# A change to a kernel

A Trainium2 kernel in raw Bass. Each change is traced through the code before it is run; then its result is given, and at the end why.

## The inputs

From the reference program:

~~~python
D_MODEL = 1024
BATCH = 1
SEQ = 1024
DEPTH = 1
GRID_W = 64
NA_HEAD_DIM = 64
NA_WIDTH = D_MODEL // 2
NA_HEADS = NA_WIDTH // NA_HEAD_DIM
NA_WIN_ROWS = 8
NA_WIN_COLS = 16
LRU_WIDTH = D_MODEL // 2
LRU_BLOCKS = 8
LRU_BLOCK_W = LRU_WIDTH // LRU_BLOCKS
LRU_C = 8.0
CONV_W = 4
FNET_WIDTH = D_MODEL // 2
FNET_GROUPS = 4
FNET_GROUP_W = FNET_WIDTH // FNET_GROUPS
N_BRANCH = 3
IN_COLS = 3 * NA_WIDTH + 2 * LRU_WIDTH + FNET_WIDTH
N_EXPERTS = 32
N_EXPERT_GROUPS = 8
EXPERTS_PER_GROUP = N_EXPERTS // N_EXPERT_GROUPS
TOP_K = 2
D_EXPERT = D_MODEL // 2
MOE_BLOCK = 128
EPS = 1e-6
kernel_name = "hybrid_na_rglru_fnet_moe_encoder"
_drawn_inputs = setup_inputs
def setup_inputs(seed: int = 0) -> dict:
    key = jax.random.key(seed)
    ks = jax.random.split(key, 32)
    L, D = DEPTH, D_MODEL
    f32 = jnp.float32
    def nrm(k, shape, fan_in, s=1.0):
        return jax.random.normal(k, shape, f32) * (s * fan_in ** -0.5)
    def small(k, shape, s=0.02):
        return jax.random.normal(k, shape, f32) * s
    u_lam = jax.random.uniform(ks[16], (L, 2, LRU_WIDTH), f32, minval=0.9, maxval=0.999)
    a_lam = u_lam ** (1.0 / LRU_C)
    lru_lambda = jnp.log(a_lam) - jnp.log1p(-a_lam)
    return {
        "x": jax.random.normal(ks[0], (BATCH, SEQ, D), f32),
        "c": jax.random.normal(ks[1], (BATCH, D), f32),
        "ada_w": nrm(ks[2], (L, D, 6 * D), D, 0.5),
        "ada_b": small(ks[3], (L, 6 * D)),
        "norm_mix_g": 1.0 + small(ks[4], (L, D), 0.05),
        "norm_ffn_g": 1.0 + small(ks[5], (L, D), 0.05),
        "w_in": nrm(ks[6], (L, D, IN_COLS), D),
        "w_branch_gate": nrm(ks[7], (L, D, N_BRANCH * D), D),
        "b_branch_gate": small(ks[8], (L, N_BRANCH * D)),
        "na_rpb": small(ks[9], (L, NA_HEADS, 2 * NA_WIN_ROWS - 1, 2 * NA_WIN_COLS - 1), 0.1),
        "lru_conv_w": nrm(ks[10], (L, CONV_W, LRU_WIDTH), CONV_W),
        "lru_conv_b": small(ks[11], (L, LRU_WIDTH)),
        "lru_w_r": nrm(ks[12], (L, 2, LRU_BLOCKS, LRU_BLOCK_W, LRU_BLOCK_W), LRU_BLOCK_W),
        "lru_b_r": small(ks[13], (L, 2, LRU_WIDTH)),
        "lru_w_i": nrm(ks[14], (L, 2, LRU_BLOCKS, LRU_BLOCK_W, LRU_BLOCK_W), LRU_BLOCK_W),
        "lru_b_i": small(ks[15], (L, 2, LRU_WIDTH)),
        "lru_lambda": lru_lambda,
        "w_proj_na": nrm(ks[17], (L, NA_WIDTH, D), NA_WIDTH),
        "w_proj_lru": nrm(ks[18], (L, LRU_WIDTH, D), LRU_WIDTH),
        "w_proj_fnet": nrm(ks[19], (L, FNET_WIDTH, D), FNET_WIDTH),
        "w_out": nrm(ks[20], (L, D, D), D),
        "w_router": nrm(ks[21], (D, N_EXPERTS), D),
        "router_bias": small(ks[22], (N_EXPERTS,), 0.01),
        "w_exp_gate": nrm(ks[23], (L, N_EXPERTS, D, D_EXPERT), D),
        "w_exp_up": nrm(ks[24], (L, N_EXPERTS, D, D_EXPERT), D),
        "w_exp_down": nrm(ks[25], (L, N_EXPERTS, D_EXPERT, D), D_EXPERT),
        "final_g": 1.0 + small(ks[26], (D,), 0.05),
    }
def setup_inputs(seed=0):
    import zlib
    import numpy as np
    out = dict(_drawn_inputs(seed))
    spreads = {}
    factors = {'b_branch_gate': 5.615, 'na_rpb': 7.632, 'lru_b_r': 29.321, 'lru_b_i': 8.0}
    for name, (base, spread) in spreads.items():
        noise = np.random.default_rng([zlib.crc32(name.encode()), seed]).standard_normal(out[name].shape)
        drawn = base * np.exp(spread * noise) if base else spread * noise
        out[name] = __import__('jax').numpy.asarray(drawn.astype(out[name].dtype))
    for name, factor in factors.items():
        out[name] = (out[name] * factor).astype(out[name].dtype)
    return out
~~~

## The kernel

This version passes the check below. Parts that the changes do not touch are left out, as marked.

~~~python
import concourse.bass as bass
from concourse import mybir
from contextlib import ExitStack
import numpy as np
D = 1024
T = 1024
P = 128
TT = T // P
KC = D // P
HALF = 512
GRID_W, ROWS = 64, 16
DH = 64
# ... lines 13 to 21 left out
CBLK = GRID_W // QC
# ... lines 23 to 25 left out
KINDS = 3
SETS = ROWS // QR * KINDS
# ... lines 28 to 30 left out
BC = BW // P
GROUPS = 4
NE, NG, EPG = 32, 8, 4
FE = 512
FC = FE // P
CAP = 32
SHIFT = 5
PAIR = 2 * CAP
NPAIR = 2048 // PAIR + NE
LIST = 2 * NPAIR + 2
RING = 10
QT = D // 4
EPS = 1e-6
NEG = -1e30
YBUF = 4
QUAD = 32
class Chain:
    def __init__(self, eng, sem):
        self.eng, self.sem, self.n, self.dyn = eng, sem, 0, None
    def mark(self, ins):
        ins.then_inc(self.sem, 1)
        self.n += 1
    def sync(self):
        self.eng.wait_ge(self.sem, self.n if self.dyn is None else self.dyn + self.n)
# ... lines 55 to 58 left out
        self.base, self.per, self.dyn = self.n, per, turn * per
# ... lines 60 to 77 left out
def build(nc, x, c, ada_w, ada_b, norm_mix_g, norm_ffn_g, w_in, w_branch_gate, b_branch_gate,
# ... lines 79 to 82 left out
    f32, f32r, i32, bf16 = mybir.dt.float32, mybir.dt.float32r, mybir.dt.int32, mybir.dt.bfloat16
    ALU, ACT, AX = mybir.AluOpType, mybir.ActivationFunctionType, mybir.AxisListType
    ADD, SUB, MUL = ALU.add, ALU.subtract, ALU.mult
    ctx = ExitStack()
    with ctx:
        ctx.enter_context(nc.allow_non_contiguous_dma("small parameter vectors are laid channel-major"))
        base = (nc.sbuf_base + 63) // 64 * 64
        def at(name, kb, shape, dt=f32):
            return nc.alloc_sbuf_tensor_at(name, shape, dt, offset=base + int(kb * 1024))
        def sem(name):
            return ctx.enter_context(nc.semaphore(name))
        xn = at("xn", 96, [P, TT, D])
        ada = [at(f"ada{i}", kb, [P, KC // 2, D]) for i, kb in enumerate((128, 144, 80))]
# ... lines 96 to 101 left out
        u_full = [at(f"u_full{i}", kb, [P, HALF]) for i, kb in enumerate((64, 66, 76, 78))]
# ... lines 103 to 126 left out
        t_a, t_b, t_c, t_d = (at(f"t_{n}", 64 + 4 * i, [P, T]) for i, n in enumerate("abcd"))
# ... lines 128 to 138 left out
        br_hi = [at(f"br_hi{i}", kb, [P, BC, T], f32r) for i, kb in enumerate((64, 112, 96))]
# ... lines 140 to 156 left out
        wr = at("wr", 202, [P, KC, NE])
        w_exp = [at(f"w_exp{r}", kb, [P, KC * FE]) for r, kb in enumerate((128, 144, 160, 80, 96, 112, 32, 48, 64, 176))]
        xg = [at(f"xg{h}", 192 + h, [P, QT]) for h in range(2)]
        xT = [at(f"xT{h}", 194 + h, [P, 2, P]) for h in range(2)]
# ... lines 161 to 167 stand in the diff
        gffn_b = at("gffn_b", 180, [P, D])
        fing = at("fing", 184, [P, D])
        res = [at(f"res{i}", 112 + 4 * i, [P, D]) for i in range(2)]
        junk2 = at("junk2", 120, [P, D])
        NM = ["score", "sel", "hit", "wgt", "rank", "slot", "ta", "tb"]
        dd = {n: at("r_" + n, 176 + i, [P, TT, NE]) for i, n in enumerate(NM)}
# ... lines 174 to 176 left out
        before = at("before", 186, [P, P])
        rbias = at("rbias", 186.5, [P, NE])
        cnt = at("cnt", 186.75, [P, 4, NE + 1])
        pairt = at("pairt", 187.5, [P, 8, TT, NG])
        slot_f = at("slot_f", 189.5, [P, 2, TT])
        slot_t = at("slot_t", 189.75, [P, 2, TT], i32)
# ... lines 183 to 188 stand in the diff
            for s in shape[1:]:
                n *= s
            t = at(name, cur[0], shape, dt)
            cur[0] += (n * 4 + 31) // 32 * 32 / 1024
            assert base + cur[0] * 1024 <= nc.sbuf_usable_end, name
            return t
        ident = small("ident", [P, P])
        cvec = small("cvec", [P, KC])
        cact = small("cact", [P, KC])
        ms = small("ms", [P, TT])
        rstd = small("rstd", [P, TT])
        mod_b = small("mod_b", [P, 2, KC])
        norm_g = small("norm_g", [P, KC])
        modv = small("modv", [P, 2, KC])
        u_scale = small("u_scale", [P, KC])
        nmax = small("nmax", [P, 2, 2])
        rsum = small("rsum", [P, 2, 2])
        rinv = small("rinv", [P, 2, 2])
        rowmask = small("rowmask", [P, 2, 2 * KR])
        conv_w = small("conv_w", [P, 4, BC])
        conv_b = small("conv_b", [P, BC])
        lru_b = small("lru_b", [P, 4, BC])
        lam = small("lam", [P, 2, BC])
        lam_t = small("lam_t", [P, 4, 2, BC])
        decay = small("decay", [P, 2, BC])
        decay2 = small("decay2", [P, 2, BC])
        ones_f = small("ones_f", [P, 1])
        bg = small("bg", [P, 3 * KC])
        ms2 = small("ms2", [P, TT])
        rstd2 = small("rstd2", [P, TT])
        tok_cur = small("tok_cur", [P, 2], i32)
        tok = small("tok", [P, TT], i32)
        quarter = small("quarter", [P, 1], i32)
        quarter_f = small("quarter_f", [P, 1])
# ... lines 223 to 235 stand in the diff
        ld_const, ld_small = sem("ld_const"), sem("ld_small")
        ld_x = [sem(f"ld_x{t}") for t in range(TT)]
        ld_ada = [sem(f"ld_ada{i}") for i in range(3)]
        ada_used = sem("ada_used")
# ... lines 240 to 256 left out
        pr_ps, gated = sem("pr_ps"), sem("gated")
        ld_wo = [sem(f"ld_wo{h}") for h in range(2)]
        wo_hi_ready, wo_ready, m_hi_ready, m_ready = (sem(n) for n in ("wo_hi_ready", "wo_ready", "m_hi_ready", "m_ready"))
        ld_gmix = sem("ld_gmix")
# ... lines 261 to 269 stand in the diff
        ld_xg, gu_ps, y_ps, st_y = ([sem(f"e_{n}{h}") for h in range(2)] for n in ("ld_xg", "gu_ps", "y_ps", "st_y"))
        xg_ps, xT_ready, silu_ready, act_ready, ht_ps, actT_ready, y_evac = (
            sem("e_" + n) for n in ("xg_ps", "xT", "silu", "act", "ht_ps", "actT", "y_evac"))
# ... lines 273 to 293 left out
        FILL = [[(kind, hp + 1) for kind in (V, K, Q)] for hp in range(PAIRS - 1)] + [[(YR, ch) for ch in range(1, BC)]]
# ... lines 295 to 298 left out
        XBANK = [4, 7, 0, 1]
        MM = 24
        HF = [slice(0, HALF), slice(HALF, T)]
        SHARE = 2 * MM * PER // UNITS
        SBANK, TBANK, YBANK = (0, 2), (3, 4), 7
# ... lines 304 to 314 left out
        def hold(eng):
            eng.sem_inc(held, 1)
        block = ctx.enter_context(nc.Block())
        @block.sync
        def _(sp):
            def load_job(k, kind, ch):
                if k >= 2:
                    sp.wait_ge(w_split, k - 1)
                cols = slice(kind * BW + ch * P, kind * BW + (ch + 1) * P)
# ... lines 324 to 345 left out
            src = bass.AP(d_rpb, 0, [[PADR * PADC, HEADS], [1, QC], [1, run]])
            sp.dma_start(skew[:].rearrange("p a b -> p (a b)")[:, 0:run], src).then_inc(ld_skew, 16)
            def store_table():
                sp.wait_ge(table_set, 1)
                for kind in range(KINDS):
                    dst = bass.AP(d_table, kind * QC * PADR * KW, [[KINDS * QC * PADR * KW, HEADS], [PADR * KW, QC], [1, PADR * KW]])
                    sp.dma_start(dst, table[:, kind].rearrange("p a b -> p (a b)")).then_inc(st_table, 16)
            def load_bias(n):
                if n >= 3:
                    sp.wait_ge(s_biased, 2 * (last_unit(n - 3) + 1))
                hp, half, kind = n // SETS, n // KINDS % 2, n % KINDS
                for side in range(2):
                    first = (((2 * hp + side) * KINDS + kind) * QC * PADR + 4 * (1 - half)) * KW
# ... lines 359 to 361 left out
            for g, w in enumerate((lru_w_r, lru_w_i)):
# ... lines 363 to 401 left out
            for b in range(3):
# ... lines 403 to 405 left out
                with sp.Fori(0, KC // 2) as two:
                    for s in range(2):
# ... lines 408 to 411 left out
                        sp.dma_start(w_raw[0][:], w_bg_v[:, :, bass.ds(dc * P + BRANCH[b], P)]).then_inc(ld_w[s], 16)
# ... lines 413 to 415 left out
                        sp.dma_start(w_pr[:], proj_v[b][:, :, bass.ds(dc * P, P)]).then_inc(ld_pr, 16)
# ... lines 417 to 427 left out
            wr_g, wr_vg = wr[:].rearrange("p c (g e) -> p c g e", e=EPG), wr_v.rearrange("p c (g e) -> p c g e", e=EPG)
            for g in range(NG):
# ... lines 430 to 433 left out
            for t in range(TT):
                if t == TT - 1:
                    sp.wait_ge(mo_ps, 2 * TT)
                    sp.dma_start(before[:], k_before).then_inc(ld_rt, 16)
                    for g in range(NG):
                        src = router_bias[EPG * group_at(g):EPG * group_at(g) + EPG].partition_broadcast(P)
                        sp.dma_start(rbias[:, EPG * g:EPG * (g + 1)], src).then_inc(ld_rt, 16)
# ... lines 441 to 443 left out
                sp.dma_start(u2_d[:, t, :], u2[:, t, :]).then_inc(st_u2, 16)
            for w in "gud":
                load_expert(1, w)
            sp.wait_ge(st_u2, 16 * TT)
# ... lines 448 to 457 stand in the diff
                sp.wait_ge(y_ps[1] if m % 3 == 2 else gu_ps[1], used[m // 3 + 1])
            for m in range(RING - 1, 3 * NE):
                if m >= RING:
# ... lines 461 to 471 left out
            sp.wait_ge(st_u2, 16 * TT)
        @block.gpsimd
        def _(pool):
            ch = Chain(pool, ch_pool)
            pool.sem_inc(pr_split, 1)
            for dst, src in [(conv_w[:, j, :], chunked(lru_conv_w[0, j])) for j in range(4)] + [
                    (conv_b[:], chunked(lru_conv_b[0])), (bg[:], chunked(b_branch_gate[0]))] + [
# ... lines 479 to 487 stand in the diff
                if wait_half is not None:
                    pool.wait_ge(job_half, wait_half)
                hold(pool)
                raw = w_raw[par] if raw is None else raw
                ch(pool.tensor_copy(w_hi[par][:], raw[:]))
                pool.tensor_tensor(w_lo[par][:], raw[:], w_hi[par][:].bitcast(f32), SUB).then_inc(w_split, 1)
# ... lines 494 to 499 left out
            for n in range(1, 2 * KC, 2):
                kc, th = n % KC, n // KC
                pool.wait_ge(u_hi_ready, n + 1)
                pool.tensor_tensor(u_lo[:, kc, HF[th]], u_full[n % 4][:], u_hi[:, kc, HF[th]].bitcast(f32), SUB).then_inc(u_lo_odd, 1)
            def build_table():
                pool.wait_ge(ld_skew, 32)
                pool.wait_ge(xt_ps, 2 * KC)
                for kind in range(KINDS):
                    c0 = QC - 8 * kind
                    mask = colmask[:, kind, :].unsqueeze(1).to_broadcast([P, PADR, KW])
                    ins = pool.tensor_tensor(table[:, kind], skew[:, :, c0:c0 + KW], mask, ADD)
                    if kind == KINDS - 1:
                        ins.then_inc(table_set, 1)
                    else:
                        ch.mark(ins)
            def mask_bias(n):
                pool.wait_ge(ld_bias[n % 3], 32 * (n // 3 + 1))
                b3 = bias[:, n % 3].rearrange("p h (r c) -> p (h r) c", c=KW)
                rows = rowmask[:, n // KINDS % 2, :].unsqueeze(2).to_broadcast([P, 2 * KR, KW])
# ... lines 519 to 524 left out
            for h in range(2):
                rows = d_y[NE * PAIR + spare * h:NE * PAIR + spare * (h + 1), :].rearrange("(p k) (a n) -> p (k a) n", p=P, n=2 * P)
                pool.dma_start(rows, zero_row[:].unsqueeze(1).to_broadcast([P, spare * D // P // (2 * P), 2 * P])).then_inc(st_y[h], 16)
# ... lines 528 to 553 left out
            for b in range(3):
                with pool.Fori(0, KC // 2) as two:
                    ch.enter(two, 4)
                    for s in range(2):
# ... lines 558 to 562 left out
                        hold(pool)
                        ch(pool.tensor_copy(w_pr_hi[s][:], w_pr[:]))
                        pool.tensor_tensor(w_pr_lo[s][:], w_pr[:], w_pr_hi[s][:].bitcast(f32), SUB).then_inc(pr_split, 1)
                    ch.leave(KC // 2)
# ... lines 567 to 578 stand in the diff
            def gather_rows(h):
                pool.indirect_dma_start(out=xg[h][:], out_offset=None, in_=u2_rows,
                                        in_offset=bass.IndirectOffsetOnAxis(ap=tok_cur[:, h:h + 1], axis=0)).then_inc(ld_xg[h], 16)
            pool.tensor_copy(tok_cur[:], tokl[:, 0:2]).then_inc(tok_ready, 1)
            pool.wait_ge(tok_ready, 1)
            for h in range(2):
                gather_rows(h)
            def next_gathers(p):
# ... lines 587 to 589 left out
                pool.tensor_copy(tok_cur[:], tokl[:, bass.ds(p * 2, 2)]).then_inc(tok_ready, 1)
                pool.wait_ge(tok_ready, p + 1)
# ... lines 592 to 595 left out
            def store_outputs(p):
                for h in range(2):
                    pool.wait_ge(y_evac, p * 2 + (h + 2))
                    hold(pool)
                    rows = d_y[bass.ds(p * PAIR + (h * CAP - PAIR), CAP), :].rearrange("t (n m) -> n t m", n=4)
# ... lines 601 to 609 left out
            for t in range(TT):
                if t >= YBUF:
                    pool.wait_ge(fin_ready_x, t - YBUF + 1)
                for k, y in enumerate((y0, y1)):
                    pool.indirect_dma_start(out=y[t % YBUF][:], out_offset=None, in_=d_y,
                                            in_offset=bass.IndirectOffsetOnAxis(ap=pair_s[:, k, t:t + 1], axis=0)).then_inc(ld_y[t % YBUF], 16)
        @block.tensor
        def _(pe):
            for s_, n_ in ((pr_ps, PR_PRIME), (acc_ps, 1), (gu_ps[1], 1), (y_ps[1], 1), (xg_ps, 1), (ht_ps, 1)):
                pe.sem_inc(s_, n_)
            def mod_vector(v):
                for h in range(2):
                    b = 2 * v + h
                    pe.wait_ge(ld_ada[b % 3], 16 * (b // 3 + 1))
                    for i in range(KC // 2):
                        kc = h * (KC // 2) + i
                        for j in range(P // QUAD):
                            last = pe.matmul(ps[QUAD * j:QUAD * (j + 1), 2 * v, 0:2 * P], crep[:, kc, :],
                                             ada[b % 3][:, i, 2 * P * j:2 * P * (j + 1)], start=(kc == 0), stop=(kc == KC - 1))
                    last.then_inc(ada_used, 1)
            pe.wait_ge(crep_ready, 1)
            def x_features(n):
# ... lines 632 to 635 left out
                for i in range(4):
                    src = xn[:, 4 * th + i, :].rearrange("p (q c) -> p c q", c=KC)[:, kc, :]
                    last = pe.transpose(ps[:, XBANK[n % 4], i * P:(i + 1) * P], src, ident[:])
                last.then_inc(xt_ps, 1)
# ... lines 640 to 662 left out
            def transpose_v(g):
                for c in range(CBLK):
                    src = vT[:, c, 4 * g:4 * g + 4, :].rearrange("p r k -> p (r k)")
                    last = pe.transpose(ps[:, 1, c * P:(c + 1) * P], src, ident[:])
                last.then_inc(vt_ps, 1)
# ... lines 668 to 677 left out
            def lru_gates(cc, d):
# ... lines 679 to 684 left out
                for g in range(2):
                    for h in range(2):
                        last = pe.matmul(ps[:, 2 * g + h, :], bd[:, (2 * g + d) * BC + cc, :], xc[:, HF[h]], start=True, stop=True)
                last.then_inc(lru_ps, 1)
            def channel_dft(g, part):
# ... lines 690 to 697 left out
                for i in range(TT // 2):
                    t = part * (TT // 2) + i
                    last = pe.matmul(ps[:, (4, 7)[i // 2], (i % 2) * 2 * P:(i % 2 + 1) * 2 * P], lx[:, 2, g, t * P:(t + 1) * P], chan[:],
                                     start=True, stop=True)
                last.then_inc(z_ps, 1)
            def position_dft(g):
# ... lines 704 to 711 left out
                for t in range(TT // 2):
                    last = pe.matmul(ps[:, 7, 0:1], z[:, 0, t, 0:P], t_nyq[:, t:t + 1], start=(t == 0), stop=(t == TT // 2 - 1))
                last.then_inc(f_ps, 1)
# ... lines 715 to 726 left out
            def scores(u):
# ... lines 728 to 731 left out
                for h in range(2):
                    own = slice(DH * h, DH * (h + 1))
                    keys = cells(kT[own, hp % 2])[:, 4 * half:4 * half + KR, COL0[c]:COL0[c] + KW]
                    pe.matmul(ps[:, SBANK[h], 0:KEYS], qT[own, hp % 2, half, c, :], keys, start=True, stop=True).then_inc(s_ps, 1)
# ... lines 736 to 749 left out
            def pair(hp):
# ... lines 751 to 756 left out
                for r in range(UNITS):
# ... lines 758 to 762 left out
                    for h in range(2):
                        pe.wait_ge(p_ready, 2 * u + h + 1)
                        for i in range(KT):
                            last = pe.transpose(ps[:, TBANK[h], i * P:(i + 1) * P], prob[:, u % 2, h, i * P:(i + 1) * P], ident[:])
                        last.then_inc(pt_ps, 1)
# ... lines 768 to 771 left out
                    cols = slice(u % 2 * P, (u % 2 + 1) * P)
                    for i in range(KT):
                        for h in range(2):
                            own = slice(DH * h, DH * (h + 1))
                            last = pe.matmul(ps[own, YBANK, cols], vtok[:, hp % 2, (half + i) * CBLK + c, own], probT[:, h, i, :],
                                             start=(i == 0), stop=(i == KT - 1))
                    last.then_inc(o_ps, 1)
# ... lines 779 to 787 left out
            for b in range(3):
                with pe.Fori(0, KC // 2) as two:
                    for s in range(2):
# ... lines 791 to 796 left out
                        for h in range(2):
                            pe.wait_ge(gated, 2 * it + (h + GATED_PRIME - 3))
                            n = 0
                            for kc in range(BC):
                                for w, x in ((w_pr_hi, br_hi[b]), (w_pr_hi, br_lo), (w_pr_lo, br_hi[b])):
                                    n += 1
                                    last = pe.matmul(ps[:, 2 * s + h, :], w[s][:, kc, :], x[:, kc, HF[h]], start=(n == 1), stop=(n == 3 * BC))
                            last.then_inc(pr_ps, 1)
# ... lines 805 to 810 left out
            for t in range(TT + 3):
                if t < TT:
                    for h in range(2):
# ... lines 814 to 819 left out
                        for kc in range(KC):
                            if t == 0 and kc % 4 == 0:
                                pe.wait_ge(wo_ready, 2 * h + kc // 4 + 1)
                            for a, b in ((m_hi, wo_hi), (m_hi, wo_lo), (m_lo, wo_hi)):
                                n += 1
                                last = pe.matmul(ps[:, q % 4, :], a[t % 2][:, kc, :], b[h][:, kc, :], start=(n == 1), stop=(n == MM))
                        last.then_inc(mo_ps, 1)
                if t >= 3:
                    pe.wait_ge(u2T_ready, t - 2)
                    if t == 3:
                        pe.wait_ge(ld_wr, 16 * NG)
                    for kc in range(KC):
                        last = pe.matmul(ps[:, 6, (t - 3) * NE:(t - 2) * NE], u2T[:, kc, :], wr[:, kc, :], start=(kc == 0), stop=(kc == KC - 1))
                    last.then_inc(ro_ps, 1)
                if 2 <= t <= TT + 1:
                    pe.wait_ge(u2_ready, t - 1)
                    v = u2[:, t - 2, :].rearrange("p (q c) -> p c q", c=KC)
                    for kc in range(KC):
                        last = pe.transpose(ps[:, 4 + kc // 4, (kc % 4) * P:(kc % 4 + 1) * P], v[:, kc, :], ident[:])
                    last.then_inc(x2t_ps, 1)
            pe.wait_ge(hit_ready, 1)
            for t in range(TT):
                for t2 in range(t + 1):
                    pe.matmul(ps[:, 7, t * NE:(t + 1) * NE], (before_b if t2 == t else ones_b)[:], hit_b[:, t2, :], start=(t2 == 0), stop=(t2 == t))
# ... lines 844 to 849 stand in the diff
                    last = pe.transpose(ps[:, h, c * P:(c + 1) * P], v[:, c, :], ident[:])
                last.then_inc(xg_ps, 1)
            def hidden_to_features(h):
                for c in range(2):
                    last = pe.transpose(ps[:, 4 + h, c * PAIR:(c + 1) * PAIR], act[h][PAIR:P, c * P:(c + 1) * P], ident[PAIR:P, PAIR:P])
                last.then_inc(ht_ps, 1)
            def gate_up(h, i):
                w = [w_exp[matrix_at(i, n)[0]] for n in "gu"]
                for kc in range(KC):
                    x = xT[h][:, kc % 2, CAP * (kc // 2):CAP * (kc // 2 + 1)]
                    for n in range(4):
                        off = kc * FE + QT * (n % 2)
                        last = pe.matmul(ps[CAP * n:CAP * (n + 1), 2 + h, 0:QT], x, w[n // 2][:, off:off + QT],
                                         start=(kc == 0), stop=(kc == KC - 1))
                last.then_inc(gu_ps[h], 1)
            def down(h, i):
                w = w_exp[matrix_at(i, "d")[0]]
                for fc in range(FC):
                    a = actT[h][:, fc % 2, CAP * (fc // 2):CAP * (fc // 2 + 1)]
                    for n in range(4):
                        off = fc * D + QT * n
                        last = pe.matmul(ps[CAP * n:CAP * (n + 1), 6 + h, 0:QT], a, w[:, off:off + QT], start=(fc == 0), stop=(fc == FC - 1))
                last.then_inc(y_ps[h], 1)
# ... lines 873 to 902 left out
        def _(sc):
            ch = Chain(sc, ch_act)
            for s_, n_ in ((silu_ready, 1), (y_evac, 3), (mrow_ready, 1), (st_mod, 16)):
                sc.sem_inc(s_, n_)
# ... lines 907 to 911 left out
            def roots(th):
                half = slice(4 * th, 4 * th + 4)
# ... lines 914 to 931 left out
            def evac(k, h, kind, ch, slot):
# ... lines 933 to 935 left out
                if kind == Q:
                    dst = qT[:, slot, h].rearrange("p c (r i) -> p r c i", i=QC)
# ... lines 938 to 949 left out
                sc.activation(dst, src, ACT.Gelu_apprx_tanh if kind == YR else ACT.Copy,
                              scale=DH ** -0.5 if kind == Q else 1.0).then_inc(job_evac, 1)
# ... lines 952 to 1032 left out
            for b in range(3):
# ... lines 1034 to 1041 left out
                with sc.Fori(0, KC // 2) as two:
                    blk = two + b * (KC // 2)
                    for s in range(2):
                        dc = two * 2 + s
                        it = dc + b * KC
                        for h in range(2):
                            if b < 2:
# ... lines 1049 to 1051 left out
                                sc.dma_start(ada_g[:], ada_v[:, kc:kc + 2, bass.ds(blk * HALF + 2 * D, HALF)]).then_inc(ld_mod, 16)
# ... lines 1053 to 1055 left out
                            sc.activation(gate[h][:], ps[:, 5 + h, :], ACT.Sigmoid,
                                          bias=bg[:, bass.ds(dc + BRANCH[b] // P, 1)]).then_inc(job_evac, 1)
                    if b < 2:
# ... lines 1059 to 1063 left out
                        sc.dma_start(d_mod.rearrange("v n -> (v n)").unsqueeze(0)[:, bass.ds(blk * HALF, HALF)], mrow[:]).then_inc(st_mod, 16)
# ... lines 1065 to 1083 left out
            sc.activation(dd["score"][:].rearrange("p a b -> p (a b)"), ps[:, 6, 0:TT * NE], ACT.Sigmoid).then_inc(score_ready, 1)
# ... lines 1085 to 1096 left out
            for t in range(TT + 1):
                if t < TT:
                    y = y0[t % YBUF]
                    sc.wait_ge(ld_y[t % YBUF], 32 * (t // YBUF + 1))
                    sc.activation(y[:], y[:], ACT.Copy, scale=pair_w[:, 0, t:t + 1]).then_inc(y_scaled, 1)
# ... lines 1102 to 1108 left out
        def _(dve):
            ch = Chain(dve, ch_dve)
            for s_, n_ in ((gated, GATED_PRIME), (ada_done, 1), (xT_ready, 1), (act_ready, 1), (actT_ready, 1)):
                dve.sem_inc(s_, n_)
            dve.wait_ge(cact_ready, 1)
            dve.tensor_copy(crep[:], cact[:].unsqueeze(2).to_broadcast([P, KC, QUAD])).then_inc(crep_ready, 1)
# ... lines 1115 to 1122 left out
            def mod_vector(v):
# ... lines 1124 to 1126 left out
                dve.tensor_tensor(v3(modtmp[:]), v3(row), diag[:].unsqueeze(2).to_broadcast([P, QUAD, KC]), MUL).then_inc(mod_read, 1)
# ... lines 1128 to 1133 left out
            for j in range(P // QUAD):
                own = slice(QUAD * j, QUAD * (j + 1))
# ... lines 1136 to 1140 left out
            for n in range(2 * KC + 1):
# ... lines 1142 to 1149 left out
                if n % 2:
# ... lines 1151 to 1153 left out
                    dve.tensor_tensor(u_lo[:, m % KC, dst], u_full[m % 4][:], u_hi[:, m % KC, dst].bitcast(f32), SUB).then_inc(u_lo_even, 1)
# ... lines 1155 to 1198 left out
            def fold_z(g):
                dve.wait_ge(z_ps, 2 * g + 2)
                half = lambda a: a.rearrange("p a b -> p (a b)")
                for i, bank in enumerate((4, 7)):
                    first, second = half(z[:, 0, 2 * i:2 * i + 2, :]), ps[:, bank, :]
                    ch(dve.tensor_tensor(half(z[:, 1, 2 * i:2 * i + 2, :]), first, second, SUB))
                    ins = dve.tensor_tensor(first, first, second, ADD)
# ... lines 1206 to 1232 left out
            def softmax(u):
# ... lines 1234 to 1241 left out
                for h in range(2):
                    dve.tensor_reduce(nmax[:, sl, h:h + 1], prob[:, sl, h, :], AX.X, ALU.max, negate=True).then_inc(s_biased, 1)
# ... lines 1244 to 1260 left out
            for b in range(3):
# ... lines 1262 to 1265 left out
                for i in range(2 * BC):
# ... lines 1267 to 1269 left out
                    ch(dve.tensor_tensor(br_lo[:, kc, HF[h]], full, br_tmp[h][:].bitcast(f32), SUB))
                    dve.tensor_copy(br_hi[b][:, kc, HF[h]], br_tmp[h][:]).then_inc(br_ready, 1)
                with dve.Fori(0, KC // 2) as two:
                    blk = two + b * (KC // 2)
                    ch.enter(two, (4, 8, 4)[b])
                    for s in range(2):
# ... lines 1276 to 1290 left out
                        for h in range(2):
                            dve.wait_ge(job_evac, 2 * (it + GATE0) + (h + 1))
                            dve.wait_ge(pr_ps, 2 * it + (h + 1 + PR_PRIME))
                            dst = merged[:, bass.ds(dc, 1), HF[h]].rearrange("p a n -> p (a n)")
# ... lines 1295 to 1304 left out
            for i in range(4):
                h, q = i // 2, i % 2
                dve.wait_ge(wo_hi_ready, i + 1)
                dve.tensor_tensor(half_of(wo_lo[h], q), half_of(wo[h], q), half_of(wo_hi[h], q).bitcast(f32), SUB).then_inc(wo_ready, 1)
# ... lines 1309 to 1311 left out
            ch.mark(dve.tensor_tensor(sh_row[:], sh_row[:], sh_b[:], ADD))
# ... lines 1313 to 1333 left out
            t3 = lambda n: dd[n][:]
            g4 = lambda a: a.rearrange("p t (g e) -> p (t g) e", e=EPG)
            dve.wait_ge(mo_ps, 2 * TT)
# ... lines 1337 to 1358 stand in the diff
            gi = gidx[:].unsqueeze(1).to_broadcast([P, TT, NG])
            ch(dve.tensor_reduce(top, gs, AX.X, ALU.max))
            tt(pairt[:, 6], gs, bc8(top), ALU.is_equal)
# ... lines 1362 to 1375 stand in the diff
            tt(t3("wgt"), t3("score"), t3("hit"), MUL)
            ch(dve.tensor_reduce(top, t3("wgt"), AX.X, ADD))
            ch(dve.reciprocal(top, top))
# ... lines 1379 to 1386 stand in the diff
            ch(dve.tensor_scalar(in_turn(cnt[:, 1, 0:NE]), cnt_i[:].rearrange("p (g e) -> p g e", e=EPG), 1.0, None, ALU.max))
            ch(dve.tensor_tensor_scan(cnt[:, 2, 1:NE + 1], cnt[:, 3, 0:NE], cnt[:, 1, 0:NE], 1.0, MUL, ADD))
            dve.tensor_copy(starts[:], cnt[0:1, 2, :]).then_inc(starts_ready, 1)
# ... lines 1390 to 1414 stand in the diff
            def row_features(h):
                dve.tensor_copy(xT[h][:].rearrange("p a b -> p (a b)"), ps[:, h, 0:2 * P]).then_inc(xT_ready, 1)
            def next_row_features(h, p):
# ... lines 1418 to 1437 left out
            for t in range(TT + 1):
                if t < TT:
                    y = y0[t % YBUF][:]
                    dve.wait_ge(y_scaled, t + 1)
                    ch(dve.scalar_tensor_tensor(y, y1[t % YBUF][:], pair_w[:, 1, t:t + 1], y, MUL, ADD))
# ... lines 1443 to 1479 left out
def kernel(**inputs):
# ... lines 1481 to 1487 left out
    for name in _INS + list(consts):
        a = _np.ascontiguousarray(consts[name] if name in consts else inputs[name])
        arrays[f"in_{name}"] = a
        args.append(nc.dram_tensor(f"in_{name}", a.shape, _mybir.dt.from_np(a.dtype), kind="ExternalInput").ap())
    args.append(nc.dram_tensor("out_0", (1, T, D), _mybir.dt.float32, kind="ExternalOutput").ap())
# ... lines 1493 to 1495 left out
~~~

## The check

Each version is built for the chip and then run in the instruction-level simulator with its race detector on. The run must end, and the outputs must be finite and agree with the reference within bounds. A version can fail by a data race, a semaphore race, a deadlock, NaN or inf, wrong values, a read of memory that it has not written, or a refusal by the build. The simulator fills memory that was never written with NaN and refuses most reads of bytes that still belong to an earlier tile.

## Change 1, to the kernel above

~~~diff
--- before.py
+++ after.py
@@ -161,7 +161,11 @@
         act = [at(f"act{h}", 196 + h, [P, QT]) for h in range(2)]
         actT = [at(f"actT{h}", 198 + 0.5 * h, [P, 2, PAIR]) for h in range(2)]
         yb = [at(f"yb{h}", 199 + h, [P, QT]) for h in range(2)]
-        tokl = at("tokl", 201, [P, LIST], i32)
+        lane_hit = at("lane_hit", 192, [P, 2 * TT, CAP])
+        turn_hit = at("turn_hit", 194, [P, 2 * TT, LIST])
+        tokl = at("tokl", 203, [P, LIST], i32)
+        count_i = at("count_i", 203.625, [P, LIST], i32)
+        count_f = at("count_f", 204.25, [P, LIST])
         y0 = [at(f"y0_{i}", 64 + 4 * i, [P, D]) for i in range(YBUF)]
         y1 = [at(f"y1_{i}", 80 + 4 * i, [P, D]) for i in range(YBUF)]
         gffn = at("gffn", 176, [P, D])
@@ -183,6 +187,11 @@
         slot_u = at("slot_u", 190, [P, 2, TT], i32)
         gidx = at("gidx", 190.25, [P, NG])
         cnt_i = at("cnt_i", 190.5, [P, NE], i32)
+        lane = at("lane", 190.75, [P, 2 * TT])
+        turn = at("turn", 190.875, [P, 2 * TT])
+        tok4 = at("tok4", 191, [P, TT])
+        first_rank = at("first_rank", 191.125, [P, EPG])
+        couples = at("couples", 180, [P, TT * NG, 6])
         cur = [205.0]
         def small(name, shape, dt=f32):
             n = 1
@@ -223,13 +232,11 @@
         pair_w = small("pair_w", [P, 2, TT])
         pair_s = small("pair_s", [P, 2, TT], i32)
         starts = small("starts", [1, NE + 1], i32)
-        zero_i = small("zero_i", [CAP, LIST], i32)
         ps = ctx.enter_context(nc.psum_tensor("ps", [P, 8, HALF], f32))
         d_rpb = nc.dram_tensor("d_rpb", (HEADS, PADR * PADC), f32, kind="Internal")
         d_table = nc.dram_tensor("d_table", (HEADS, KINDS, QC, PADR, KW), f32, kind="Internal")
         d_mod = nc.dram_tensor("d_mod", (4, D), f32, kind="Internal").ap()
         d_u2 = nc.dram_tensor("d_u2", (T, D), f32, kind="Internal").ap()
-        d_list = nc.dram_tensor("d_list", (CAP * LIST, 1), i32, kind="Internal").ap()
         d_y = nc.dram_tensor("d_y", (NPAIR * PAIR, D), f32, kind="Internal").ap()
         held = sem("held")
         ch_dve, ch_act, ch_pool = sem("ch_dve"), sem("ch_act"), sem("ch_pool")
@@ -261,9 +268,9 @@
         ld_rows, ld_wr = sem("ld_rows"), sem("ld_wr")
         mo_ps, x1_half, ms2_ready, root2, u2_ready, x2t_ps, u2T_ready, ro_ps = (sem(n) for n in (
             "mo_ps", "x1_half", "ms2_ready", "root2", "u2_ready", "x2t_ps", "u2T_ready", "ro_ps"))
-        st_u2, st_zero = sem("st_u2"), sem("st_zero")
-        ld_rt, score_ready, hit_ready, rank_ps, slots_ready, starts_ready, st_list, ld_list, tok_ready = (sem(n) for n in (
-            "ld_rt", "score_ready", "hit_ready", "rank_ps", "slots_ready", "starts_ready", "st_list", "ld_list", "tok_ready"))
+        st_u2 = sem("st_u2")
+        ld_rt, score_ready, hit_ready, rank_ps, count_ready, slots_ready, late_hits, early_hits, list_ps, starts_ready, tok_ready = (sem(n) for n in (
+            "ld_rt", "score_ready", "hit_ready", "rank_ps", "count_ready", "slots_ready", "late_hits", "early_hits", "list_ps", "starts_ready", "tok_ready"))
         zero_set = sem("zero_set")
         ld_wt = [sem(f"e_ld{r}") for r in range(RING)]
         quarter_ready, tok_ready4 = sem("e_quarter"), sem("e_tok4")
@@ -448,10 +455,7 @@
             sp.wait_ge(x2t_ps, TT)
             for w in "gud":
                 load_expert(2, w)
-            sp.wait_ge(st_list, 16 * 2 * TT)
-            for q in range(4):
-                sp.dma_start(tokl[CAP * q:CAP * (q + 1), :], d_list.rearrange("(p l) o -> p (l o)", p=CAP)).then_inc(ld_list, 16)
-            sp.wait_ge(slots_ready, 1)
+            sp.wait_ge(slots_ready, 2)
             sp.wait_ge(starts_ready, 1)
             used = [None] + [sp.value_load(starts[0:1, i + 1:i + 2], min_val=i + 2, max_val=NPAIR + 1) for i in range(NE)]
             def wait_used(m):
@@ -479,9 +483,7 @@
                     (lru_b[:, 2 * g + d, :], chunked(v[0, d])) for g, v in enumerate((lru_b_r, lru_b_i)) for d in range(2)] + [
                     (lam[:, d, :], chunked(lru_lambda[0, d])) for d in range(2)]:
                 pool.dma_start(dst, src).then_inc(ld_small, 16)
-            ch.mark(pool.memset(zero_i[:], 0))
             ch(pool.iota(tok[:], [[P, TT]], base=0, channel_multiplier=1))
-            pool.dma_start(d_list.rearrange("(p l) o -> p (l o)", p=CAP), zero_i[:]).then_inc(st_zero, 16)
             pool.iota(quarter[:], [[0, 1]], base=0, channel_multiplier=1).then_inc(quarter_ready, 1)
             def split(k, par, need, wait_half, raw=None):
                 pool.wait_ge(ld_w[par], need)
@@ -567,12 +569,9 @@
             for t in range(TT):
                 pool.wait_ge(m_hi_ready, t + 1)
                 pool.tensor_tensor(m_lo[t % 2][:], merged[:, :, t * P:(t + 1) * P], m_hi[t % 2][:].bitcast(f32), SUB).then_inc(m_ready, 1)
-            pool.wait_ge(slots_ready, 1)
-            pool.wait_ge(st_zero, 16)
-            for k in range(2):
-                for t in range(TT):
-                    pool.indirect_dma_start(out=d_list, out_offset=bass.IndirectOffsetOnAxis(ap=slot_t[:, k, t:t + 1], axis=0),
-                                            in_=tok[:, t:t + 1], in_offset=None).then_inc(st_list, 16)
+            ch(pool.iota(count_i[:], [[1, LIST]], base=0, channel_multiplier=0))
+            pool.tensor_copy(count_f[:], count_i[:]).then_inc(count_ready, 1)
+            pool.wait_ge(starts_ready, 1)
             end = pool.value_load(starts[0:1, NE:NE + 1], min_val=NE + 1, max_val=NPAIR + 1)
             pool.wait_ge(st_u2, 16 * TT)
             pool.wait_ge(tok_ready4, 1)
@@ -844,6 +843,14 @@
             for t in range(TT):
                 last = pe.matmul(ps[:, 7, TT * NE:(TT + 1) * NE], ones_b[:], hit_b[:, t, :], start=(t == 0), stop=(t == TT - 1))
             last.then_inc(rank_ps, 1)
+            pe.wait_ge(early_hits, 1)
+            for i in range(2 * TT):
+                if i == TT:
+                    pe.wait_ge(late_hits, 1)
+                for q in range(P // CAP):
+                    last = pe.matmul(ps[CAP * q:CAP * (q + 1), 2, 0:LIST], lane_hit[:, i, :], turn_hit[:, i, :],
+                                     start=(i == 0), stop=(i == 2 * TT - 1))
+            last.then_inc(list_ps, 1)
             def rows_to_features(h):
                 v = xg[h][:].rearrange("p (m c) -> p c m", c=2)
                 for c in range(2):
@@ -1337,22 +1344,30 @@
             ch.mark(dve.memset(ones_b[:], 1.0))
             for g in range(NG):
                 ch.mark(dve.memset(gidx[:, g:g + 1], float(group_at(g) - NG)))
+            ch.mark(dve.memset(cnt[:, 3, :], 1.0))
+            ch.mark(dve.memset(cnt[:, 2, :], 1.0))
+            for e in range(EPG):
+                ch.mark(dve.memset(first_rank[:, e:e + 1], float(EPG - 1 - e)))
+            dve.wait_ge(quarter_ready, 1)
+            ch(dve.tensor_single_scalar(quarter[:], quarter[:], SHIFT, ALU.arith_shift_right))
+            ch(dve.tensor_copy(quarter_f[:], quarter[:]))
+            ch(dve.tensor_copy(tok4[:], tok[:]))
+            ch(dve.tensor_scalar(tok4[:], tok4[:], 4.0, None, MUL))
+            dve.wait_ge(count_ready, 1)
             dve.wait_ge(ld_rt, 16 * (NG + 1))
             ch(dve.tensor_copy(before_b[:], before[:]))
             dve.wait_ge(score_ready, 1)
             ch(dve.tensor_tensor(t3("sel"), t3("score"), rbias[:].unsqueeze(1).to_broadcast([P, TT, NE]), ADD))
             pt = [pairt[:, i].rearrange("p t g -> p (t g)") for i in range(8)]
-            se = [g4(t3("sel"))[:, :, e] for e in range(EPG)]
+            se = g4(t3("sel"))
             tt = lambda o, a, b, op: ch(dve.tensor_tensor(o, a, b, op))
-            tt(pt[0], se[0], se[1], ALU.max)
-            tt(pt[1], se[0], se[1], ALU.min)
-            tt(pt[2], se[2], se[3], ALU.max)
-            tt(pt[3], se[2], se[3], ALU.min)
-            tt(pt[4], pt[0], pt[2], ALU.max)
-            tt(pt[5], pt[0], pt[2], ALU.min)
-            tt(pt[1], pt[1], pt[3], ALU.max)
-            tt(pt[5], pt[5], pt[1], ALU.max)
-            tt(pt[4], pt[4], pt[5], ADD)
+            def each_couple(op):
+                for a, at0 in ((0, 0), (1, 3), (2, 5)):
+                    n = EPG - 1 - a
+                    ch.mark(dve.tensor_tensor(couples[:, :, at0:at0 + n], se[:, :, a:a + 1].to_broadcast([P, TT * NG, n]), se[:, :, a + 1:], op))
+                ch.sync()
+            each_couple(ADD)
+            ch(dve.tensor_reduce(pt[4], couples[:], AX.X, ALU.max))
             gs = pairt[:, 4]
             top = slot_f[:, 0, :]
             bc8 = lambda a: a.unsqueeze(2).to_broadcast([P, TT, NG])
@@ -1362,14 +1377,17 @@
             tt(pairt[:, 6], pairt[:, 6], gi, MUL)
             ch(dve.tensor_reduce(top, pairt[:, 6], AX.X, ALU.min))
             tt(pairt[:, 7], gi, bc8(top), ALU.is_equal)
-            rk = g4(t3("ta"))
-            for e in range(EPG):
-                ch(dve.memset(rk[:, :, e], float(EPG - 1 - e)))
-            for a in range(EPG):
-                for b in range(a + 1, EPG):
-                    tt(pt[0], se[a], se[b], ALU.is_ge)
-                    tt(rk[:, :, b], rk[:, :, b], pt[0], ADD)
-                    tt(rk[:, :, a], rk[:, :, a], pt[0], SUB)
+            rk = g4(t3("tb"))
+            each_couple(ALU.is_ge)
+            start_at = lambda a: first_rank[:, a:].unsqueeze(1).to_broadcast([P, TT * NG, EPG - a])
+            ch.mark(dve.tensor_reduce(pt[0], couples[:, :, 0:3], AX.X, ADD))
+            ch.mark(dve.tensor_tensor(pt[1], couples[:, :, 3], couples[:, :, 4], ADD))
+            ch(dve.tensor_tensor(rk[:, :, 1:], couples[:, :, 0:3], start_at(1), ADD))
+            ch.mark(dve.tensor_scalar(rk[:, :, 0], pt[0], -1.0, float(EPG - 1), MUL, ADD))
+            ch(dve.tensor_tensor(rk[:, :, 2:], rk[:, :, 2:], couples[:, :, 3:5], ADD))
+            ch.mark(dve.tensor_tensor(rk[:, :, 1], rk[:, :, 1], pt[1], SUB))
+            ch.mark(dve.tensor_tensor(rk[:, :, 3], rk[:, :, 3], couples[:, :, 5], ADD))
+            ch(dve.tensor_tensor(rk[:, :, 2], rk[:, :, 2], couples[:, :, 5], SUB))
             ch(dve.scalar_tensor_tensor(g4(t3("hit")), rk, 1.5, pt[7].unsqueeze(2).to_broadcast([P, TT * NG, EPG]), ALU.is_lt, MUL))
             dve.tensor_copy(hit_b[:], t3("hit")).then_inc(hit_ready, 1)
             bc32 = lambda a: a.unsqueeze(2).to_broadcast([P, TT, NE])
@@ -1379,8 +1397,6 @@
             tt(t3("wgt"), t3("wgt"), bc32(top), MUL)
             dve.wait_ge(rank_ps, 1)
             ch(dve.tensor_copy(cnt[:, 0, 0:NE], ps[:, 7, TT * NE:(TT + 1) * NE]))
-            ch.mark(dve.memset(cnt[:, 3, :], 1.0))
-            ch.mark(dve.memset(cnt[:, 2, :], 1.0))
             in_turn = lambda a: a.rearrange("p (e g) -> p g e", e=EPG)
             ch(dve.tensor_scalar(cnt_i[:], cnt[:, 0, 0:NE], float(PAIR - 1), None, ADD))
             ch(dve.tensor_single_scalar(cnt_i[:], cnt_i[:], SHIFT + 1, ALU.arith_shift_right))
@@ -1390,25 +1406,35 @@
             ch(dve.tensor_scalar(cnt[:, 3, 0:NE].rearrange("p (g e) -> p g e", e=EPG), in_turn(cnt[:, 2, 0:NE]), float(PAIR), float(1 - PAIR), MUL, ADD))
             tt(t3("slot"), ps[:, 7, 0:TT * NE].rearrange("p (t e) -> p t e", e=NE), cnt[:, 3, 0:NE].unsqueeze(1).to_broadcast([P, TT, NE]), ADD)
             tt(t3("slot"), t3("slot"), t3("hit"), MUL)
+            flat_slot = slot_f[:].rearrange("p k t -> p (k t)")
+            ch.mark(dve.tensor_reduce(slot_f[:, 0, :], t3("slot"), AX.X, ALU.max))
+            ch(dve.tensor_reduce(slot_f[:, 1, :], t3("slot"), AX.X, ADD))
+            ch(dve.tensor_tensor(slot_f[:, 1, :], slot_f[:, 1, :], slot_f[:, 0, :], SUB))
+            ch(dve.tensor_scalar(pair_s[:], slot_f[:], 1.0, None, SUB))
+            ch.mark(dve.tensor_single_scalar(slot_u[:], pair_s[:], CAP - 1, ALU.bitwise_and))
+            ch(dve.tensor_single_scalar(slot_t[:], pair_s[:], SHIFT, ALU.arith_shift_right))
+            dve.tensor_copy(turn[:], slot_t[:].rearrange("p k t -> p (k t)")).then_inc(slots_ready, 1)
+            dve.wait_ge(slots_ready, 1)
+            ch(dve.tensor_copy(lane[:], slot_u[:].rearrange("p k t -> p (k t)")))
+            lanes = count_f[:, 0:CAP].unsqueeze(1).to_broadcast([P, 2 * TT, CAP])
+            ch(dve.tensor_tensor(lane_hit[:], lanes, lane[:].unsqueeze(2).to_broadcast([P, 2 * TT, CAP]), ALU.is_equal))
             for k in range(2):
-                top = slot_f[:, k, :]
-                ch(dve.tensor_reduce(top, t3("slot"), AX.X, ALU.max))
-                tt(t3("ta"), t3("slot"), bc32(top), ALU.is_equal)
-                tt(t3("tb"), t3("ta"), t3("wgt"), MUL)
-                ch(dve.tensor_reduce(pair_w[:, k, :], t3("tb"), AX.X, ADD))
-                if k == 0:
-                    tt(t3("ta"), t3("ta"), t3("slot"), MUL)
-                    tt(t3("slot"), t3("slot"), t3("ta"), SUB)
-            ch(dve.tensor_scalar(slot_f[:], slot_f[:], 1.0, None, SUB))
-            ch(dve.tensor_copy(pair_s[:], slot_f[:]))
-            ch(dve.tensor_single_scalar(slot_u[:], pair_s[:], CAP - 1, ALU.bitwise_and))
-            ch(dve.tensor_single_scalar(slot_t[:], pair_s[:], SHIFT, ALU.arith_shift_right))
-            dve.scalar_tensor_tensor(slot_t[:], slot_u[:], float(LIST), slot_t[:], MUL, ADD).then_inc(slots_ready, 1)
-            dve.wait_ge(quarter_ready, 1)
-            ch(dve.tensor_single_scalar(quarter[:], quarter[:], SHIFT, ALU.arith_shift_right))
-            ch(dve.tensor_copy(quarter_f[:], quarter[:]))
-            dve.wait_ge(ld_list, 16 * 4)
-            dve.tensor_scalar(tokl[:], tokl[:], 4.0, quarter_f[:], MUL, ADD).then_inc(tok_ready4, 1)
+                own = lane_hit[:, TT * k:TT * (k + 1), :]
+                ch.mark(dve.tensor_tensor(own, own, tok4[:].unsqueeze(2).to_broadcast([P, TT, CAP]), MUL))
+            steps = count_f[:].unsqueeze(1).to_broadcast([P, TT, LIST])
+            for k, ready in enumerate((early_hits, late_hits)):
+                own = slice(TT * k, TT * (k + 1))
+                dve.tensor_tensor(turn_hit[:, own, :], steps, turn[:, own].unsqueeze(2).to_broadcast([P, TT, LIST]), ALU.is_equal).then_inc(ready, 1)
+            own_slot = [t3("ta"), t3("tb")]
+            for k in range(2):
+                ch.mark(dve.tensor_tensor(own_slot[k], t3("slot"), bc32(slot_f[:, k, :]), ALU.is_equal))
+            ch.sync()
+            dve.wait_ge(list_ps, 1)
+            dve.tensor_scalar(tokl[:], ps[:, 2, 0:LIST], quarter_f[:], None, ADD).then_inc(tok_ready4, 1)
+            for k in range(2):
+                ch(dve.tensor_tensor(own_slot[k], own_slot[k], t3("wgt"), MUL))
+                ch(dve.tensor_reduce(pair_w[:, k, :], own_slot[k], AX.X, ADD))
+            dve.sem_inc(slots_ready, 1)
             def hidden_features(h, p):
                 dve.wait_ge(ht_ps, p * 2 + h)
                 dve.tensor_copy(actT[h][:].rearrange("p a b -> p (a b)"), ps[:, 4 + h, 0:4 * CAP]).then_inc(actT_ready, 1)
~~~

### Trace

1. Hunks in order.
- SBUF: `lane_hit` 192, `turn_hit` 194, `tokl` moved to 203, `count_i` 203.625, `count_f` 204.25.
- SBUF: `lane`, `turn`, `tok4`, `first_rank` at 190.75 to 191.125; `couples` at 180.
- `zero_i`, `d_list`, `st_zero`, `st_list`, `ld_list` removed; `count_ready`, `early_hits`, `late_hits`, `list_ps` added.
- SP waits `slots_ready` 2; its list loads are gone.
- Pool loses the zero store and the scatters, gains the count iota and a wait on `starts_ready`.
- PE gains 64 matmuls into bank 2, columns 0:LIST.
- DVE: early memsets, group score and ranks through `couples`, list built through `lane_hit`/`turn_hit`, `tokl` from PSUM, `pair_w` computed last.

2. Sizes. NPAIR = 2048/64 + 32 = 64, so LIST = 130. `lane_hit` is 16*32*4 = 2048 B, 192 to 194. `turn_hit` is 16*130*4 = 8320 B, 194 to 202.125, so 128 B of `wr` (202 to 203) are overwritten. Does the router still read `wr`? DVE writes `turn_hit` after `dve.wait_ge(score_ready, 1)`, and the score needs all router matmuls. Harmless. `tokl` ends at 203.508, `count_i` at 204.133, `count_f` at 204.758, below `cur = [205.0]`. No printed tensor starts between 203 and 205; tenants in left-out lines cannot be judged.

3. Area 176 to 192. `cnt_i` ends at 190.625; `lane` 190.75 to 190.8125, `turn` to 190.9375, `tok4` 191 to 191.031, `first_rank` to 191.141. No overlap. `couples` is 64*6*4 = 1536 B, 180 to 181.5, over `rank` and the first half of `slot`. `slot` is first written after `rank_ps`, when the last `couples` read has been synced by `ch(...rk[:, :, 2]...)`. The early memsets follow `dve.wait_ge(mo_ps, 2 * TT)`, the wait that also admits the `before` load at 186. `cnt` at 186.75 does not touch `before` or `rbias`.

4. Group score. `each_couple` writes a=0 into 0:3 (01,02,03), a=1 into 3:5 (12,13), a=2 into 5 (23); broadcast widths 3, 2, 1 match `se[:, :, a+1:]`. The maximum of all six sums is the sum of the two largest, the same as the old `pt[4]`. The writes are disjoint elements and `ch.sync()` follows.

5. Ranks by hand. Old: r0 = 3-c01-c02-c03; r1 = 2+c01-c12-c13; r2 = 1+c02+c12-c23; r3 = c03+c13+c23. New: `rk[1:]` = (c01,c02,c03)+(2,1,0); r0 = -pt0+3; `rk[2:]` += (c12,c13); r1 -= pt1; r3 += c23; r2 -= c23. Equal. Does any read lack a sync? The marked `pt[0]` and `pt[1]` are covered by the next `ch`, which waits for the whole count; r1 and r3 come after the sync on `rk[2:]`. `pt[7]` survives, and `rk` now lives in `tb`.

6. Slots. Each token has exactly two hits, with slots at least 1, so sum minus max is the second slot, exact as small integers. `slot_f` is kept unshifted for the later `is_equal`; `pair_s` gets slot minus 1. For slot 70: pair_s 69, lane 69 & 31 = 5, turn 69 >> 5 = 2. The old scatter wrote index 5*130+2, row 5 column 2, the same cell. The turn is at most 127, inside 0..129. Both marked and chained writes end before `turn` and `lane` read them; `turn` itself is covered by `dve.wait_ge(slots_ready, 1)`.

7. List matmul. `lane_hit[:, i, :]` is [128,32] stationary, `turn_hit[:, i, :]` is [128,130] moving, output 32 partitions at 32q, within one bank. Output[l, c] sums 4*tok where lane = l and turn = c; each slot is owned once, so the sum is 4*tok, at most 4092, and empty cells give 0 as the zero fill did. Index i = k*8+t matches `"p k t -> p (k t)"`. Start at i=0 happens in each quadrant, and the Trainium skill's PSUM page says that `first_mm` clears bank times written quadrants, so the four interleaved groups do not clear each other.

8. Does PE see the multiplied `lane_hit`? The multiplications for k=0 and k=1 are only `ch.mark`ed; `early_hits` comes from the later `turn_hit` operation on DVE. That rests on completion in order. The skill's PSUM page calls the VectorE queue strict FIFO; with one full `turn_hit` operation behind, the products are written before that operation completes. Between DVE operations themselves, `lane_hit` is read back only after a `ch`. PE takes i=8 after `late_hits`, and both `turn_hit` halves are disjoint.

9. Bank 2. The last earlier use is output half q=14, evacuated before the router score can exist, hence before `early_hits`. DVE reads bank 2 after `list_ps`. The next writer, `gate_up(0)`, needs gathered rows, which need `tok_ready4`, which is set by that read. DVE reads only bank 7 while the list matmuls could run, so no collision.

10. Inputs of the new operations. `tok` is iota'd under `ch` on Pool before the iota that signals `quarter_ready`, and DVE waits for that. `count_f` is signalled by `count_ready`. `quarter_f` is synced. `tokl` = PSUM + `quarter_f`, one PSUM input and a pointer scalar: legal.

11. Deadlock. Pool reaches `count_ready` after `m_ready` work that also precedes `mo_ps` 16; then it waits `starts_ready`, which DVE gives after `rank_ps`. PE gives `rank_ps` before waiting `early_hits`. DVE waits `list_ps` only after both hits. No cycle.

12. Reuse. Do the gathers into `xg` (192) race the PE reads of `lane_hit`? `list_ps` precedes `tok_ready4`, which Pool awaits. The same chain covers `xT`, `act`, `yb` over `turn_hit`. `w_exp[9]` (176 to 192) is loaded after `slots_ready` 2; the second count is a `sem_inc` issued after `ch` has waited for the last `pair_w` reduce, and all readers of `turn`, `tok4` and `slot_f` are earlier. `pair_w` is finished after `tok_ready4`, but ScalarE reads it after gathered outputs that depend on later DVE copies.

13. Removed waits. Each of `st_zero`, `st_list`, `ld_list` loses producer and consumer together in the diff. Pool's final gather of `pair_s` is covered by `tok_ready4`. Whether a left-out line waits `slots_ready` 1 to overwrite 176 to 192 is not visible.

14. Weighing. No fault was met. The riskiest access is PE reading `lane_hit` under `early_hits`, closed by the later `.then_inc(ready, 1)` on the same in-order engine; next are the unseen earlier tenants of 203 to 205. The forecast is that the version passes.

Verdict before the run: it passes the check (chance of passing: 77 in 100).

### Result

The version passed the check. It also gave the right result on a Trainium2 chip.

## Why change 1 passed

A near version read memory that it had not written, or went out of bounds:

~~~text
RuntimeError: Attempt to read data for sbuf tensor starts_229 (id: 186) accessed memory that's uninitialized
~~~

From that version to this one:

~~~diff
--- before.py
+++ after.py
@@ -572,4 +572,5 @@
             ch(pool.iota(count_i[:], [[1, LIST]], base=0, channel_multiplier=0))
             pool.tensor_copy(count_f[:], count_i[:]).then_inc(count_ready, 1)
+            pool.wait_ge(starts_ready, 1)
             end = pool.value_load(starts[0:1, NE:NE + 1], min_val=NE + 1, max_val=NPAIR + 1)
             pool.wait_ge(st_u2, 16 * TT)
~~~

The easiest place to break is Pool's register read of `starts`. The old `pool.wait_ge(slots_ready, 1)` stood before `end = pool.value_load(starts[0:1, NE:NE + 1], ...)`. DVE issued the `slots_ready` increment after the copy into `starts`, with synchronised `ch` operations between, so that wait also protected the load. The change removes it together with the scatters.

The remaining `pool.wait_ge(st_u2, 16 * TT)` and `pool.wait_ge(tok_ready4, 1)` stand after the load, so they cannot protect it. The work in front, `count_i` and `count_f`, does not depend on the router. DVE waits for `count_ready` before it goes on to write `starts`.

The near version lacks only `pool.wait_ge(starts_ready, 1)`, and its run stopped with a read of `starts_229` as `uninitialized`. The message names the tensor but not the reader; the Pool load is likely, because the differing line orders that load and SP keeps its own `sp.wait_ge(starts_ready, 1)`. Here `dve.tensor_copy(starts[:], cnt[0:1, 2, :]).then_inc(starts_ready, 1)` signals on completion of the write, so the load finds written bytes. The rule is in the code's semaphores and the message; the Trainium skill's architecture page adds that engines synchronise only through semaphores.

The trace in hindsight. The forecast was right. The nearest step is 11, "then it waits `starts_ready`, which DVE gives after `rank_ps`": the order is correct, but it is used only against a deadlock, not to ask who writes `starts` before Pool's load. Step 13 lists three removed semaphores and omits the removed Pool wait on `slots_ready`, which had covered that load. One supporting remark is false: step 9 says that DVE reads bank 7 while the list matmuls could run, but its bank 7 reads end before `early_hits`, and it reads no PSUM from there until `list_ps`. The conclusion of no collision stands.

Steps 2 and 13 left open the earlier tenants of 203 to 205 and a possible hidden waiter on `slots_ready`; the pass in the simulator and the correct chip run show no failure from either in those runs. Step 8 leans on the queue order and pipe drain for `lane_hit`; the run agrees but does not prove that ordering in general.

To carry over. When a change deletes work together with the wait in front of it, list every later read on that engine which the wait also covered, here a register load of `starts`, and find for each a remaining wait on its writer's completion.
